# A change to a kernel

A Trainium2 kernel in raw Bass. Each change is traced through the code before it is run; then its result is given, and at the end why.

## The inputs

From the reference program:

~~~python
D_MODEL = 1024
BATCH = 1
SEQ = 512
DEPTH = 2
DEC_BATCH = 8
DEC_SEQ = 4
PAST_LEN = 2048
PAGE_SIZE = 128
HEAD_DIM = 64
A_HEADS = 4
B_HEADS = 6
C_HEADS = 6
A_W = A_HEADS * HEAD_DIM
B_W = B_HEADS * HEAD_DIM
C_W = C_HEADS * HEAD_DIM
MIX_W = A_W + B_W + C_W
CHUNK = 128
PATTERNS = ((128, 1), (512, 4), (2048, 16))
MAX_WINDOW = 2048
QBLK = 128
ROT_DIM = HEAD_DIM // 4
ROPE_THETA = 500000.0
CONV_W = 4
DELTA_CHUNK = 64
N_GROUPS = 4
EXP_PER_GROUP = 8
N_EXPERTS = N_GROUPS * EXP_PER_GROUP
TOP_K = 2
D_EXPERT = 256
MOE_TOKEN_BLOCK = 1024
EPS = 1e-6
PROJ_SIZES = (A_W, A_W, B_W, B_W, B_W, C_W, C_W, C_W, C_W, C_HEADS, C_HEADS)
PROJ_W = 2 * A_W + 3 * B_W + 4 * C_W + 2 * C_HEADS
kernel_name = 'hymba_gmlp_dilated_gdn_hmoe_step'
_drawn_inputs = setup_inputs
def setup_inputs(seed: int = 0) -> dict:
    key = jax.random.key(seed)
    ks = jax.random.split(key, 24)
    f32 = jnp.float32
    win_rows = min(MAX_WINDOW, PAST_LEN)
    def nrm(k, shape, scale):
        return jax.random.normal(k, shape, f32) * scale
    dt = jnp.exp(jax.random.uniform(ks[13], (DEPTH, C_HEADS), f32, math.log(1e-3), math.log(1e-1)))
    return {
        'x_prompt': nrm(ks[0], (BATCH, SEQ, D_MODEL), 1.0),
        'x_sample': nrm(ks[1], (DEC_BATCH, DEC_SEQ, D_MODEL), 1.0),
        'cache_win_k': nrm(ks[2], (DEPTH, DEC_BATCH, win_rows, B_HEADS, HEAD_DIM), 1.0),
        'cache_win_v': nrm(ks[3], (DEPTH, DEC_BATCH, win_rows, B_HEADS, HEAD_DIM), 1.0),
        'state_conv': nrm(ks[4], (DEPTH, DEC_BATCH, CONV_W - 1, 3 * C_W), 1.0),
        'state_delta': nrm(ks[5], (DEPTH, DEC_BATCH, C_HEADS, HEAD_DIM, HEAD_DIM), 0.1),
        'norm1_g': 1.0 + nrm(ks[6], (DEPTH, D_MODEL), 0.1),
        'w_in': nrm(ks[7], (DEPTH, D_MODEL, PROJ_W), D_MODEL ** -0.5),
        'a_vnorm_g': 1.0 + nrm(ks[8], (DEPTH, A_W), 0.1),
        'a_ws': nrm(ks[9], (DEPTH, A_HEADS, CHUNK, CHUNK), CHUNK ** -0.5),
        'a_bs': 1.0 + nrm(ks[10], (DEPTH, A_HEADS, CHUNK), 0.1),
        'c_conv_w': nrm(ks[11], (DEPTH, CONV_W, 3 * C_W), 0.5),
        'c_a_log': jnp.log(jax.random.uniform(ks[12], (DEPTH, C_HEADS), f32, 1.0, 16.0)),
        'c_dt_bias': dt + jnp.log(-jnp.expm1(-dt)),
        'c_norm_g': 1.0 + nrm(ks[14], (DEPTH, HEAD_DIM), 0.1),
        'w_out': nrm(ks[15], (DEPTH, MIX_W, D_MODEL), MIX_W ** -0.5),
        'norm2_g': 1.0 + nrm(ks[16], (DEPTH, D_MODEL), 0.1),
        'w_group': nrm(ks[17], (DEPTH, D_MODEL, N_GROUPS), D_MODEL ** -0.5),
        'w_router': nrm(ks[18], (DEPTH, D_MODEL, N_EXPERTS), D_MODEL ** -0.5),
        'w1': nrm(ks[19], (DEPTH, N_EXPERTS, D_MODEL, D_EXPERT), D_MODEL ** -0.5),
        'w3': nrm(ks[20], (DEPTH, N_EXPERTS, D_MODEL, D_EXPERT), D_MODEL ** -0.5),
        'w2': nrm(ks[21], (DEPTH, N_EXPERTS, D_EXPERT, D_MODEL), D_EXPERT ** -0.5),
        'final_g': 1.0 + nrm(ks[22], (D_MODEL,), 0.1),
    }
def setup_inputs(seed=0):
    import zlib
    import numpy as np
    out = dict(_drawn_inputs(seed))
    spreads = {}
    factors = {}
    for name, (base, spread) in spreads.items():
        noise = np.random.default_rng([zlib.crc32(name.encode()), seed]).standard_normal(out[name].shape)
        drawn = base * np.exp(spread * noise) if base else spread * noise
        out[name] = __import__('jax').numpy.asarray(drawn.astype(out[name].dtype))
    for name, factor in factors.items():
        out[name] = (out[name] * factor).astype(out[name].dtype)
    return out
~~~

## The kernel

This version passes the check below. Parts that the changes do not touch are left out, as marked.

~~~python
from contextlib import ExitStack
import numpy as np
import concourse.bass as bass
from concourse import mybir
F32 = mybir.dt.float32
U32 = mybir.dt.uint32
I32 = mybir.dt.int32
ALU = mybir.AluOpType
ACT = mybir.ActivationFunctionType
AX = mybir.AxisListType.X
DEPTH, D, SEQ, DB, DS, PAST = 2, 1024, 512, 8, 4, 2048
NP, KT = SEQ // 128, D // 128
# ... lines 13 to 15 left out
HD, AH, BH, CH = 64, 4, 6, 6
AW, BW, CW = AH * HD, BH * HD, CH * HD
# ... lines 18 to 28 left out
BK, BV, CZ, PW = BQ + BW, BQ + 2 * BW, BQ + 3 * BW, BQ + 3 * BW + CW
# ... lines 30 to 35 left out
def constants():
# ... lines 37 to 40 left out
    same = blk[:, None] == blk[None, :]
    t["ident"] = np.eye(128)
# ... lines 43 to 101 left out
    at, parts, n = {}, [], 0
    for k, v in t.items():
        v = np.asarray(v, f)
        at[k] = (n, v.shape[0], v.shape[1])
# ... lines 106 to 112 left out
BATCHES = (slice(0, NT - 2), slice(NT - 2, NT))
# ... lines 114 to 119 left out
    at = len(SIDE_POINTS) * t + SIDE_POINTS.index(point)
    return [n for n in range(NSIDE) if n * points // NSIDE == at]
def side_jobs(n):
# ... lines 123 to 128 left out
    return a, v + ([("S", i)] if i < STEPS else [])
def schedule():
# ... lines 131 to 145 left out
    for t in range(NT):
# ... lines 147 to 165 left out
        if t < NP:
# ... lines 167 to 172 left out
            for m, b in enumerate((32, 64)):
                a += [("T", t, b), ("Y", t, b)]
                side(6 + 2 * m)
                v += [("X", t, b)]
                side(7 + 2 * m)
        v += [("u", t)]
        a += [("wT", t, c) for c in range(2 if t < NP else 1)]
        v += [("qdT", t)]
# ... lines 181 to 187 stand in the diff
    for G in range(2):
        for g in range(3):
            a += [("kd", G, b, g) for b in range(4)]
            a += [("kr", G, b, g) for b in range(4)]
        v += [("sd", G), ("sr", G), ("sn", G)]
        v += [("ov", 0)] if G else []
# ... lines 194 to 212 left out
def build(nc, ins, outs, consts_at, h_rows, y_rows):
    c_dram = ins["consts"]
    ctx = ExitStack()
    with ctx:
# ... lines 217 to 225 left out
        work = sb("work", 12 * CW)
        small = sb("small", 600)
        state = sb("state", CW)[:, :]
# ... lines 229 to 238 left out
        ident = const("ident")
# ... lines 240 to 283 left out
        N_, NT_, U_, T_, Y_, aT_, kb_, rw_, qd_, kd_, N2_, N2T_ = (c1(CW) for _ in range(12))
        Sp_ = state
        BIG_ = [work[0:2 * NS, at:at + DB * HD] for at in (3 * CW, 6 * CW, 6 * CW + DB * HD)]
        NN_, KD2_ = work[0:2 * NS, 11 * CW:11 * CW + 192], work[0:2 * NS, 11 * CW + 192:12 * CW]
        A32_, A64_, N4_, N4T_ = (c2(CW) for _ in range(4))
        S4_ = ring[:, 2 * SLOT:2 * SLOT + 3 * DB * HD]
        E_, ET_ = (c2(CW) for _ in range(2))
        KZ_ = c2(CH * 128).rearrange("p (h n) -> p h n", h=CH)
        KQ_ = c2(2 * CW)
        WS_ = KQ_[:, 192:384]
        dec2_ = KQ_[:, 384:384 + 3 * DB].rearrange("p (g b) -> p g b", g=3)
        Sg_ = c2(CW)
# ... lines 296 to 298 left out
        O_ = c2(CW)
# ... lines 300 to 382 left out
        class Signals:
            def __init__(self, L):
                self.layer = L
                def signal(name):
                    return ctx.enter_context(nc.semaphore(f"{name}_{L}"))
                self.act_filled = signal("act_filled")
                self.act_drained = signal("act_drained")
# ... lines 390 to 399 left out
                self.silu_done = signal("silu_done")
                self.tail_copied = signal("tail_copied")
                self.vn_ready = signal("vn_ready")
                self.rope_done = signal("rope_done")
                self.gate_asked = signal("gate_asked")
                self.gate_got = signal("gate_got")
# ... lines 406 to 411 stand in the diff
                self.sprob_got = signal("sprob_got")
                self.mix_ready = signal("mix_ready")
                self.probs_asked = signal("probs_asked")
                self.probs_ready = signal("probs_ready")
                self.qblk_ready = signal("qblk_ready")
                self.sprob_ready = signal("sprob_ready")
# ... lines 418 to 437 left out
        V_AT = {k: i for i, k in enumerate(v_jobs)}
        assert len(A_AT) == len(a_jobs) and len(V_AT) == len(v_jobs)
# ... lines 440 to 445 left out
        def v_bank(n):
            return psum[4 + n % 4]
        def hd(ap, n=CH):
            return ap.rearrange("p (h n) -> p h n", h=n)
# ... lines 450 to 458 left out
        def win_cols(L, slot, at, c0, n, pitch=None, to=0):
# ... lines 460 to 505 left out
        per = [0, 0, 0, 0]
# ... lines 507 to 541 left out
        def _(sp):
# ... lines 543 to 546 left out
            def used_up(n):
# ... lines 548 to 551 left out
                if n < 14:
# ... lines 553 to 555 left out
                    return s.vec_filled, V_AT[("ov", G)] + 1
                return s.vec_filled, V_AT[("out", n - 14, OUT_ORDER[-1])] + 1
# ... lines 558 to 574 left out
            for L in range(DEPTH):
# ... lines 576 to 584 left out
                sp.wait_ge(s.vec_drained, V_AT[("tail", 2)] + 1)
# ... lines 586 to 593 left out
                sp.wait_ge(s.vec_drained, V_AT[("X", NP - 1, 64)] + 1)
                for g in range(3):
                    sp.dma_start(state_tile(g), layer_of(ins["state_delta"], L)[:, 2 * g:2 * g + 2].rearrange("b h k v -> (h k) b v")).then_inc(state_loaded, 16)
                sp.wait_ge(s.vec_filled, V_AT[("O", STEPS - 1)] + 1)
                sp.wait_ge(pool_stored, (L + 1) * (16 * STORES))
                stream(L, 8)
                sp.wait_ge(s.vec_drained, V_AT[("S4", 2)] + 1)
# ... lines 601 to 672 left out
        def _(pool):
# ... lines 674 to 679 left out
            for L in range(DEPTH):
# ... lines 681 to 696 left out
                pool.wait_ge(s.vec_drained, V_AT[("S", NP - 1, 1)] + 1)
                for hh in range(2):
                    pool.dma_start(layer_of(outs["delta_prompt"], L).rearrange("b (g h) k v -> h k (b g) v", h=2)[hh],
                                   hd(state[64 * hh:64 * hh + 64, :])[:, hh::2, :]).then_inc(pool_stored, 16)
# ... lines 701 to 703 left out
                pool.wait_ge(s.vec_drained, V_AT[("list", 1)] + 1)
# ... lines 705 to 716 left out
                for e in range(NE):
# ... lines 718 to 720 left out
                    pool.wait_ge(s.act_drained, A0 + 2 * e + 2)
# ... lines 722 to 724 left out
        def _(act):
            steps = [0]
            roots, asked = [0], [0]
            def get(label):
                act.wait_ge(s.act_filled, A_AT[label] + 1)
                return a_bank(A_AT[label])
# ... lines 731 to 735 left out
            def enter(L):
                for t in range(NT + 1):
# ... lines 738 to 743 left out
                    if t >= 1:
# ... lines 745 to 747 left out
                        if L < DEPTH:
                            if u >= 2:
                                act.wait_ge(of_layer[L].vec_filled, V_AT[("norm1", u - 2, 1)] + 1)
                            act.wait_ge(row_root, L * NT + u + 1)
                            act.activation(hst[u % 2][0:ROWS[u]], x[0:ROWS[u], u, :], ACT.Copy,
                                           scale=rstd[0:ROWS[u], u:u + 1]).then_inc(of_layer[L].rows_ready, 1)
            for L in range(DEPTH):
# ... lines 755 to 758 left out
                act.activation(taps, bank[:, 0:NCT * 28].rearrange("p (c n) -> p c n", c=NCT), ACT.Copy).then_inc(s.act_drained, 1)
                for i in range(NCT + 1):
                    if i < NCT:
# ... lines 762 to 766 left out
                        if i % 3 == 0:
                            bank = get(("convR", i // 3))
                            for q in range(4):
                                at = 384 * (i // 3) + 96 * q
                                out = act.activation(conv_rows[:, at:at + 96], bank[NS * q:NS * q + NS, 0:96], ACT.Copy)
                            out.then_inc(s.act_drained, 1)
                        bank = get(("convP", i))
                        act.activation(c[:, 3:3 + SEQ], bank[:, 0:SEQ], ACT.Copy).then_inc(s.act_drained, 1)
                        bank = get(("convS", i))
                        act.activation(seqs[:, :, 3:7], bank[:, 0:NS].rearrange("p (b n) -> p b n", b=DB), ACT.Copy).then_inc(s.act_drained, 1)
                        if i == 0:
                            act.wait_ge(s.act_drained, A_AT[("tapsT",)] + 1)
                        act.activation(seqs[:, :, 0:3], taps[:, i, 0:24].rearrange("p (b n) -> p b n", b=DB), ACT.Copy).then_inc(s.conv_in, 1)
                    if i >= 1:
                        j = i - 1
                        act.wait_ge(s.conv_done, j + 1)
                        if j >= 2:
                            act.wait_ge(s.vec_filled, V_AT[("qkvS", j - 2)] + 1)
# ... lines 785 to 791 left out
                where = {"A": ((AU, A_COLS[0]), (AU + A_COLS[0], A_COLS[1])), "B": ((BQ, BW), (BK, BW)), "C": ((BV, BW), (CZ, CW))}
# ... lines 793 to 803 left out
                for piece in "ABC":
                    for t in range(NT):
                        for j, (c, n) in enumerate(where[piece]):
# ... lines 807 to 809 left out
                            if t == NP:
                                for q in range(4):
                                    out = act.activation(proj[0:NS, NP, c + n // 4 * q:c + n // 4 * (q + 1)],
                                                         bank[NS * q:NS * q + NS, 0:n // 4], ACT.Copy)
                                out.then_inc(s.act_drained, 1)
                                continue
                            act.activation(proj[0:ROWS[t], t, c:c + n], bank[0:ROWS[t], 0:n], ACT.Copy).then_inc(s.act_drained, 1)
                    if piece == "A":
                        delta_gates()
                act.wait_ge(s.act_drained, A_AT[("C", NT - 1, 1)] + 1)
                act.activation(proj[:, 0:NP, CZ:CZ + CW], proj[:, 0:NP, CZ:CZ + CW], ACT.Silu).then_inc(z_ready, 1)
                act.activation(proj[0:NS, NP, CZ:CZ + CW], proj[0:NS, NP, CZ:CZ + CW], ACT.Silu).then_inc(z_ready, 1)
                def side(t, point):
                    for n in beside(t, point):
                        if n < 6:
                            name, g = ("bq", "bk")[n % 2], n // 2
                            bank = get((name, g))
                            act.activation((qTb, kTb)[n % 2][g], bank[:, 0:SEQ], ACT.Copy).then_inc(s.act_drained, 1)
                            bank = get((name + "s", g))
                            act.activation((qTs, kTs)[n % 2][g], bank[:, 0:NS], ACT.Copy).then_inc(s.act_drained, 1)
# ... lines 830 to 837 left out
                        if 0 <= j < STEPS:
                            keys = 128 * (j % NP + 1)
                            bank = get(("P", j))
                            if j >= 2:
                                act.wait_ge(s.vec_filled, V_AT[("O", j - 2)] + 1)
                            act.activation(probT[j % 2][:, 0:keys], bank[:, 0:keys], ACT.Copy).then_inc(s.act_drained, 1)
                for t in range(NT):
                    r, w = ROWS[t], (64 if t < NP else NS)
                    bank = get(("cg", t))
                    if t < NP:
                        act.activation(ex_cg[:, 0:24], bank[:, 0:24], ACT.Exp).then_inc(s.act_drained, 1)
                    else:
                        act.activation(ex_cg[0:r, 0:12], bank[0:r, 0:12], ACT.Exp)
                        act.activation(ex_cg[:, 12:60], bank[:, 12:60], ACT.Exp).then_inc(s.act_drained, 1)
                    for label, dst in (("D", E_), ("DT", ET_)):
                        bank = get((label, t))
                        act.activation(dst[0:r, 0:CH * w], bank[0:r, 0:CH * w], ACT.Exp).then_inc(s.act_drained, 1)
                    def out(label, dst, n=CW, rr=r):
                        bank = get(label)
                        act.activation(dst[0:rr, 0:n], bank[0:rr, 0:n], ACT.Copy).then_inc(s.act_drained, 1)
# ... lines 858 to 861 left out
                    if t < NP:
# ... lines 863 to 868 left out
                            root(o_ss)
                        side(t, 5)
                        for m, b in enumerate((32, 64)):
                            out(("T", t, b), T_)
                            out(("Y", t, b), Y_)
                            side(t, 6 + 2 * m)
# ... lines 875 to 881 stand in the diff
                        bank = get(("wT", t, 0))
                        root(o_ss)
                        act.activation(ET_[:, 0:192].rearrange("p (g n) -> p g n", g=3)[:, :, 0:NS],
                                       bank[:, 0:3 * NS].rearrange("p (g n) -> p g n", g=3), ACT.Copy).then_inc(s.act_drained, 1)
                act.wait_ge(s.vec_drained, V_AT[("S4", 2)] + 1)
                for g in range(3):
                    act.dma_start(layer_of(outs["delta_sample"], L)[:, 2 * g:2 * g + 2].rearrange("b h k v -> (h k) b v"), state_tile(g)).then_inc(state_stored, 16)
                for G in range(2):
                    for g in range(3):
                        for i, (name, dst, cols) in enumerate((("kd", keys_d, 384), ("kr", keys_r, 512))):
                            if g >= 1:
                                act.wait_ge(s.keys_used, 4 * G + 2 * (g - 1) + i + 1)
                            elif G == 1:
                                act.wait_ge(s.vec_filled, V_AT[(("sd", "sr")[i], 0)] + 1)
                            for b in range(4):
                                bank = get((name, G, b, g))
                                act.activation(dst[b], bank[:, 0:cols], ACT.Copy).then_inc(s.act_drained, 1)
# ... lines 899 to 902 left out
                for t in range(NT):
                    for h in range(2):
                        bank = get(("mixT", t, h))
                        ks = mix_tiles(t, h)
                        act.activation(hT[:, ks[0]:ks[0] + len(ks), 128 * t:128 * t + ROWS[t]],
                                       bank[:, 0:len(ks) * ROWS[t]].rearrange("p (k n) -> p k n", k=len(ks)), ACT.Copy).then_inc(s.act_drained, 1)
# ... lines 909 to 914 left out
                for i, t in enumerate(OUT_ORDER):
                    r = ROWS[t]
                    act.wait_ge(s.vec_drained, V_AT[("out", 1, t)] + 1)
# ... lines 918 to 929 left out
                def silu(k, rnd):
                    act.wait_ge(s.vec_filled, rnd * (2 * EUN) + (V0 + 2 * k + 2))
                    act.activation(gate_act[k % 2], v_bank(V0 + 2 * k + 1)[:, 0:128], ACT.Silu).then_inc(s.act_gated, 1)
                def hidden_out(k, rnd):
                    act.wait_ge(s.act_filled, rnd * (2 * EUN) + (A0 + 2 * k + 1))
                    act.activation(hidT[k % 2], a_bank(A0 + 2 * k)[:, 0:128], ACT.Copy).then_inc(s.act_drained, 1)
                def result_out(k, rnd):
                    act.wait_ge(s.act_filled, rnd * (2 * EUN) + (A0 + 2 * k + 2))
                    act.wait_ge(rows_stored[k % 3], L * (16 * per_buffer[k % 3]) + rnd * (16 * EUN // 3) + 16 * (k // 3) + 16)
                    act.activation(rows_out[k % 3], a_bank(A0 + 2 * k + 1)[:, :], ACT.Copy).then_inc(s.act_drained, 1)
# ... lines 940 to 960 left out
        def delta_tile(pe, s, t, job, after, tr, side):
            r, w = ROWS[t], (64 if t < NP else NS)
            chunks = [0, 64] if t < NP else [0]
            prompt = t < NP
            LE, GT = (const("le"), const("gt")) if prompt else (const("le4"), const("gt4"))
            def each(label, lhs, rhs, n=w, of_heads=range(CH)):
                bank, done = job(label)
                for h in of_heads:
                    for c in chunks:
                        mm = pe.matmul(bank[c:c + w, n * h:n * h + n], lhs(h, c), rhs(h, c), start=True, stop=True)
# ... lines 971 to 976 stand in the diff
            mm = pe.matmul(bank[0:r, 0:CH], LE, g, start=True, stop=True)
            pe.matmul(bank[0:r, CH:2 * CH], GT, g, start=True, stop=True)
            if prompt:
                for c in range(2):
                    mm = pe.matmul(bank[:, 12 + 6 * c:18 + 6 * c], const(f"ch{c}"), g, start=True, stop=True)
# ... lines 982 to 988 left out
            for label, src in (("qT", qkv[0:r, t, 0:CW]), ("kT", qkv[0:r, t, CW:2 * CW]), ("bT", kb_[0:r])):
                bank, done = job((label, t))
                for gg in range(3):
                    mm = tr(bank[:, r * gg:r * gg + r], src[:, 128 * gg:128 * gg + 128])
                mm.then_inc(done, 1)
            side(0)
            after(("bT", t))
            kq = KQ_[:, 0:6 * r].rearrange("p (g m n) -> p g m n", g=3, m=2)
# ... lines 997 to 1000 left out
            each(("AA", t), lambda h, c: kqc(h, c, 0), kTc)
            for i, hs in enumerate((range(0, 4), range(4, 6))):
                bank, done = job((f"AT{i}", t))
                for h in hs:
                    for c in chunks:
                        mm = pe.matmul(bank[c:c + w, 2 * w * (h - hs[0]):2 * w * (h - hs[0] + 1)].rearrange("p (m n) -> p m n", m=2),
                                       kTc(h, c), kqc(h, c, slice(0, 2)), start=True, stop=True)
# ... lines 1008 to 1010 left out
            each(("N2", t), of(NT_), of(N_))
            each(("N2T", t), of(N_), of(NT_))
            side(2)
            after(("N2", t))
            after(("N2T", t))
            if prompt:
                each(("N4", t), of(N2T_), of(N2_))
                each(("N4T", t), of(N2_), of(N2T_))
            each(("M1", t), of(N2_), of(U_))
            side(3)
            after(("M1", t))
            if prompt:
                after(("N4", t))
                each(("N8", t), of(N4T_), of(N4_))
                each(("M2", t), of(N4_), of(U_))
                side(4)
                after(("M2", t))
                after(("N8", t))
                each(("M3", t), of(N2_), of(U_))
# ... lines 1030 to 1040 stand in the diff
            each(("u", t), of(U_), lambda h, c: qkv[c:c + w, t, 2 * CW + 64 * h:2 * CW + 64 * h + 64], n=64)
            for ci, c in enumerate(chunks):
                bank, done = job(("wT", t, ci))
                for h in range(CH):
                    mm = pe.matmul(bank[64 * (h % 2):64 * (h % 2) + 64, w * (h // 2):w * (h // 2) + w],
                                   rw_[c:c + w, 64 * h:64 * h + 64], U_[c:c + w, w * h:w * h + w], start=True, stop=True)
                mm.then_inc(done, 1)
            bank, done = job(("qdT", t))
            for gg in range(3):
                mm = tr(bank[:, r * gg:r * gg + r], qd_[0:r, 128 * gg:128 * gg + 128])
            mm.then_inc(done, 1)
            side(10)
            after(("qdT", t))
# ... lines 1054 to 1079 stand in the diff
                    after(("S", t, ci))
                return
            pe.wait_ge(state_loaded, s.layer * 48 + 48)
            bank, done = job(("wS4",))
            for h in range(CH):
                p, g = 64 * (h % 2), h // 2
                dst = bank[p:p + 64, 64 * g:64 * g + 64].rearrange("p (m b s) -> p m b s", m=2, b=DB)
                src = ET_[p:p + 64, 64 * g:64 * g + 64].rearrange("p (m b s) -> p m b s", m=2, b=DB)
# ... lines 1088 to 1090 left out
            after(("wS4",))
            bank, done = job(("wST",))
            for g in range(3):
                mm = tr(bank[0:64, 128 * g:128 * g + 128], WS_[:, 64 * g:64 * g + 64])
# ... lines 1095 to 1097 left out
            for h in range(CH):
                mm = pe.matmul(bank[0:NS, 64 * h:64 * h + 64], aT_[0:NS, NS * h:NS * h + NS], N_[0:NS, 64 * h:64 * h + 64], start=True, stop=True)
            mm.then_inc(done, 1)
            for g in range(3):
                pe.wait_ge(s.expand_ready, g + 1)
                bank, done = job(("S4", g))
                for m in range(2):
                    rows = slice(NS * m, NS * m + NS)
# ... lines 1106 to 1108 left out
        def _(pe):
            def job(label):
                if label in A_AT:
                    n = A_AT[label]
                    if n >= 4:
                        pe.wait_ge(s.act_drained, n - 3)
                    return a_bank(n), s.act_filled
                n = V_AT[label]
                if n >= 4:
                    pe.wait_ge(s.vec_drained, n - 3)
                return v_bank(n), s.vec_filled
            def after(label):
                if label in A_AT:
                    pe.wait_ge(s.act_drained, A_AT[label] + 1)
                else:
                    pe.wait_ge(s.vec_drained, V_AT[label] + 1)
            def arrived(L, n):
                pe.wait_ge(slot_full[HOME[n]], L * SLOT_TOTAL[HOME[n]] + full_at[n])
            def tr(out, in_, start=True):
                r = in_.shape[0]
                return pe.transpose(out, in_, ident[0:r, 0:r])
# ... lines 1130 to 1133 left out
            for L in range(DEPTH):
                s = of_layer[L]
                if L:
                    pe.wait_ge(of_layer[L - 1].act_drained, A0 + 2 * NE)
# ... lines 1138 to 1140 left out
                for c in range(NCT):
                    mm = tr(bank[:, 28 * c:28 * c + 28], state_rows[:, 128 * c:128 * c + 128])
                mm.then_inc(done, 1)
                for t in range(NT):
                    pe.wait_ge(s.rows_ready, t + 1)
                    r = ROWS[t]
                    for h in range(2):
                        bank, done = job(("norm1", t, h))
                        for k in range(4):
                            mm = tr(bank[:, k * r:k * r + r], hst[t % 2][0:r, 4 * h + k::KT])
                        mm.then_inc(done, 1)
                after(("norm1", NT - 1, 1))
# ... lines 1153 to 1159 left out
                for i in range(NCT + 2):
                    if i < NCT:
# ... lines 1162 to 1171 left out
                        if i % 3 == 0:
                            after(("convR", n))
                        bank, done = job(("convS", i))
                        tr(bank[:, 0:NS], conv_rows[:, 128 * i:128 * i + 128]).then_inc(done, 1)
                    if i >= 2:
# ... lines 1177 to 1179 left out
                        for t in range(NP):
                            mm = tr(bank[:, 128 * t:128 * t + 128], sil[j % 2][:, 128 * t:128 * t + 128])
                        mm.then_inc(done, 1)
                        bank, done = job(("qkvS", j))
                        tr(bank[0:NS, 0:128], sil[j % 2][:, SEQ:NTOK]).then_inc(done, 1)
                pe.wait_ge(s.tail_copied, NCT)
                for i in range(3):
                    bank, done = job(("tail", i))
                    for c in range(3):
                        mm = tr(bank[0:27, 128 * c:128 * c + 128], tail[:, 3 * i + c, :])
                    mm.then_inc(done, 1)
                def spatial_gating():
                    pe.wait_ge(mlp_params, L * 48 + 48)
                    bank, done = job(("wsT",))
                    for h in range(AH):
                        mm = tr(bank[:, 128 * h:128 * h + 128], ws_raw[:, h, :])
                    mm.then_inc(done, 1)
                    after(("wsT",))
# ... lines 1198 to 1201 left out
                    after(("rep",))
# ... lines 1203 to 1206 left out
                    after(("ws4",))
# ... lines 1208 to 1216 left out
                for p, piece in enumerate("ABC"):
# ... lines 1218 to 1221 left out
                    parts = {"A": (ringv(n, 0, 524)[:, :, 0:A_COLS[0]], ringv(n, 0, 524)[:, :, A_COLS[0]:524]), "B": (ringv(n, 0, 768)[:, :, 0:384], ringv(n, 0, 768)[:, :, 384:768]),
# ... lines 1223 to 1234 left out
                def side(t, point):
                    for n in beside(t, point):
                        if n < 6:
# ... lines 1238 to 1243 left out
                            tr(bank[:, 0:NS], proj[0:NS, NP, c + 128 * g:c + 128 * g + 128]).then_inc(done, 1)
# ... lines 1245 to 1299 left out
                def probs_across(G):
# ... lines 1301 to 1310 left out
                    tr(bank[0:NS, 0:128], sprob[G][:, 896:928]).then_inc(done, 1)
# ... lines 1312 to 1457 left out
                def hidden_across(k, rnd):
                    pe.wait_ge(s.vec_drained, rnd * (2 * EUN) + (V0 + 2 * k + 2))
                    pe.wait_ge(s.act_drained, rnd * (2 * EUN) + (A0 + 2 * k - 3))
                    pe.sem_inc(aside, 1)
                    pe.transpose(a_bank(A0 + 2 * k)[:, 0:128], hid[k % 2], ident).then_inc(s.act_filled, 1)
                def down(k, rnd):
                    w2 = down_home(k).rearrange("p (j d) -> p j d", j=2)
                    pe.wait_ge(s.down_full[k % 4], rnd * (16 * EUN // 4) + 16 * (k // 4 + 1))
                    pe.wait_ge(s.act_drained, rnd * (2 * EUN) + (A0 + 2 * k + 1))
# ... lines 1467 to 1492 left out
                with pe.If(over > CAP):
                    pe.wait_ge(s.act_drained, A0 + 2 * NE)
# ... lines 1495 to 1518 left out
        def delta_names(t):
            r, w = ROWS[t], (64 if t < NP else NS)
            prompt = t < NP
            m = ("gtc", "lec", "idc", "nlow16", "nup16") if prompt else ("gt4", "le4", "ident", "nlow4", "nup4")
            q, k, v = (qkv[0:r, t, CW * i:CW * i + CW] for i in range(3))
            return r, w, prompt, [const(n)[0:r, 0:w] for n in m], q, k, v, CH * w
        def delta_prepare(dve, s, t, then):
            r, w, prompt, (gtc, lec, idc, nlow, nup), q, k, v, ew = delta_names(t)
            then(dve.tensor_tensor(hd(qkv[0:r, t, 0:2 * CW], 12), hd(qkv[0:r, t, 0:2 * CW], 12), inner(l2[0:r, t, :], 64), ALU.mult))
# ... lines 1528 to 1531 left out
            dve.tensor_tensor(hd(kb_[0:r]), hd(k), bt, ALU.mult).then_inc(s.delta_in, 1)
            gb = inner(decay[0:r, t, :], w)
            dve.tensor_tensor(hd(N2_[0:r, 0:ew]), mid(gtc, CH), gb, ALU.mult).then_inc(s.delta_in, 1)
            dve.tensor_tensor(hd(N2T_[0:r, 0:ew]), mid(lec, CH), gb, ALU.mult).then_inc(s.delta_in, 1)
            dve.tensor_tensor(hd(v), hd(v), bt, ALU.mult)
        def delta_norm(dve, s, t, then, inv_root):
            r = ROWS[t]
            dve.wait_ge(z_ready, s.layer * 2 + 2)
            o = O_[0:r, :]
            then(dve.tensor_tensor(Sg_[0:r, :], o, o, ALU.mult))
            then(dve.tensor_reduce(o_ss[0:r, :], hd(Sg_[0:r, :]), AX, ALU.add))
            then(dve.tensor_scalar(o_ss, o_ss, 1.0 / HD, EPS, ALU.mult, ALU.add))
            inv_root(o_ss)
            then(dve.tensor_tensor(hd(o), hd(o), inner(o_ss[0:r, :], HD), ALU.mult))
            then(dve.tensor_tensor(hd(o), hd(o), mid(c_gain[0:r, :], CH), ALU.mult))
            z = proj[0:r, t, CZ:CZ + CW]
# ... lines 1548 to 1552 left out
        def delta_vec(dve, s, t, then, get, kept, inv_root, side):
            r, w, prompt, (gtc, lec, idc, nlow, nup), q, k, v, ew = delta_names(t)
            dve.wait_ge(s.delta_in, 3 * t + 3)
            dve.wait_ge(s.act_drained, A_AT[("cg", t)] + 1)
            dve.tensor_tensor(hd(rw_[0:r]), hd(kb_[0:r]), inner(ex_cg[0:r, 0:CH], 64), ALU.mult)
            dve.tensor_tensor(hd(qd_[0:r]), hd(q), inner(ex_cg[0:r, 0:CH], 64), ALU.mult)
            dve.tensor_tensor(hd(kd_[0:r]), hd(k), inner(ex_cg[0:r, CH:2 * CH], 64), ALU.mult).then_inc(s.delta_w, 1)
            kq = KQ_[:, 0:6 * r].rearrange("p (g m n) -> p g m n", g=3, m=2)
            bank = get(("qT", t))
            kept(dve.tensor_copy(kq[:, :, 1, :], hd(bank[:, 0:3 * r], 3)))
            bank = get(("kT", t))
            for hh in range(2):
                p = slice(64 * hh, 64 * hh + 64)
                ins = dve.tensor_copy(KZ_[p, hh::2, 0:r], hd(bank[p, 0:3 * r], 3))
            kept(ins)
            bank = get(("bT", t))
            kept(dve.tensor_copy(kq[:, :, 0, :], hd(bank[:, 0:3 * r], 3)))
            side(0)
            dve.wait_ge(s.act_drained, A_AT[("DT", t)] + 1)
            bank = get(("AA", t))
            kept(dve.tensor_tensor(T_[0:r, 0:ew], bank[0:r, 0:ew], E_[0:r, 0:ew], ALU.mult), ("AA", t))
            A = hd(T_[0:r, 0:ew])
            dve.tensor_tensor(hd(N_[0:r, 0:ew]), A, mid(nlow, CH), ALU.mult)
            if prompt:
                dve.tensor_tensor(hd(A32_), A, mid(const("low32"), CH), ALU.mult)
                dve.tensor_tensor(hd(A64_), A, mid(const("low64"), CH), ALU.mult)
            for i, (h0, h1) in enumerate(((0, 4), (4, 6))):
                bank = get((f"AT{i}", t))
                pair = bank[0:r, 0:2 * w * (h1 - h0)].rearrange("p (h m n) -> p h m n", h=h1 - h0, m=2)
                e = hd(ET_[0:r, 0:ew])[:, h0:h1, :]
                dve.tensor_tensor(hd(NT_[0:r, 0:ew])[:, h0:h1, :], pair[:, :, 0, :], e, ALU.mult)
                kept(dve.tensor_tensor(hd(aT_[0:r, 0:ew])[:, h0:h1, :], pair[:, :, 1, :], e, ALU.mult), (f"AT{i}", t))
            then(dve.tensor_tensor(hd(NT_[0:r, 0:ew]), hd(NT_[0:r, 0:ew]), mid(nup, CH), ALU.mult))
            dve.tensor_tensor(hd(aT_[0:r, 0:ew]), hd(aT_[0:r, 0:ew]), mid(lec, CH), ALU.mult)
            dve.tensor_tensor(hd(U_[0:r, 0:ew]), hd(NT_[0:r, 0:ew]), mid(idc, CH), ALU.add).then_inc(s.delta_w, 1)
            dve.wait_ge(s.delta_w, 2 * t + 2)
            side(1)
            def copy(label, dst):
                bank = get(label)
                kept(dve.tensor_copy(dst, bank[0:dst.shape[0], 0:dst.shape[1]]), label)
            def more(label, op=ALU.add):
                bank = get(label)
                kept(dve.tensor_tensor(U_[0:r, 0:ew], U_[0:r, 0:ew], bank[0:r, 0:ew], op), label)
            copy(("N2T", t), N2T_[0:r, 0:ew])
            side(2)
            if prompt:
                copy(("N4T", t), N4T_)
            more(("M1", t))
            side(3)
            if prompt:
# ... lines 1603 to 1608 left out
                for m, b in enumerate((32, 64)):
                    side(6 + 2 * m)
                    more(("X", t, b), ALU.subtract)
                    side(7 + 2 * m)
                delta_prepare(dve, s, t + 1, then)
            else:
# ... lines 1615 to 1626 stand in the diff
                        p = slice(64 * hh, 64 * hh + 64)
# ... lines 1628 to 1634 stand in the diff
                kept(dve.tensor_copy(ET_[:, 0:192].rearrange("p (g n) -> p g n", g=3)[:, :, NS:2 * NS],
                                     bank[:, 0:3 * NS].rearrange("p (g n) -> p g n", g=3)))
                for m in range(2):
                    dve.tensor_copy(KD2_[NS * m:NS * m + NS, :].rearrange("p (g v) -> p g v", g=3),
                                    kd_[0:NS, :].rearrange("p (g m v) -> p g m v", g=3, m=2)[:, :, m, :])
                    dve.tensor_copy(dec2_[64 * m:64 * m + 64], ex_cg[64 * m:64 * m + 64, 12:60].rearrange("p (g m b) -> p g m b", g=3, m=2)[:, :, m, :])
# ... lines 1641 to 1643 left out
                for m in range(2):
                    one = [x.rearrange("p (g m v) -> p g m v", g=3, m=2)[:, :, m, :] for x in (E_[0:NS], bank[0:NS, 0:CW])]
                    ins = dve.tensor_tensor(NN_[NS * m:NS * m + NS].rearrange("p (g v) -> p g v", g=3), one[0], one[1], ALU.subtract)
                then(ins)
                dve.tensor_tensor(N_[0:NS, :], E_[0:NS, :], bank[0:NS, 0:CW], ALU.subtract).then_inc(s.delta_state, 1)
# ... lines 1649 to 1651 left out
                kept(dve.tensor_copy(O_[0:NS, :], bank[NS:2 * NS, 0:CW]), ("wST",))
# ... lines 1653 to 1657 left out
                kept(dve.tensor_tensor(O_[0:NS, :], O_[0:NS, :], bank[0:NS, 0:CW], ALU.add))
# ... lines 1659 to 1662 left out
                dve.wait_ge(s.vec_drained, V_AT[("S4", 2)] + 1)
# ... lines 1664 to 1668 left out
        def route_masks(dve, s, g, then):
# ... lines 1670 to 1682 left out
            dve.tensor_tensor(glog[:, ts, 0:NG], logit[:, ts, 0:NG], inner(ga[:, ts], NG), ALU.subtract).then_inc(s.route_asked, 1)
# ... lines 1684 to 1686 left out
            dve.tensor_tensor(p1[:, ts], top[:, ts, 1], top[:, ts, 0], ALU.subtract).then_inc(s.route_asked, 1)
# ... lines 1688 to 1724 left out
        def route_weights(dve, s, g, then):
# ... lines 1726 to 1738 left out
            dve.tensor_tensor(w2_[:, :, ts], p2[:, :, ts], f2[:, :, ts], ALU.subtract)
# ... lines 1740 to 1744 left out
        def _(dve):
# ... lines 1746 to 1750 left out
            def get(label):
                dve.wait_ge(s.vec_filled, V_AT[label] + 1)
                return v_bank(V_AT[label])
            def kept(ins, label=None):
                ins.then_inc(s.vec_drained, 1)
                if label is not None:
                    dve.wait_ge(s.vec_drained, V_AT[label] + 1)
# ... lines 1758 to 1795 left out
            for L in range(DEPTH):
# ... lines 1797 to 1846 left out
                dve.wait_ge(s.act_drained, A_AT[("A", NT - 1, 1)] + 1)
# ... lines 1848 to 1892 left out
                dve.wait_ge(s.act_drained, A_AT[("B", NT - 1, 1)] + 1)
# ... lines 1894 to 1911 left out
                dve.wait_ge(s.act_drained, A_AT[("C", NT - 1, 1)] + 1)
# ... lines 1913 to 1941 left out
                for G in range(2):
                    if G == 0:
                        then(dve.memset(qblk, 0.0))
                        dve.wait_ge(s.act_drained, A_AT[("bks", 2)] + 1)
# ... lines 1946 to 1969 left out
                dve.wait_ge(s.vec_drained, V_AT[("oT", 1)] + 1)
# ... lines 1971 to 1998 left out
                for i, t in enumerate(OUT_ORDER):
                    if i == NT - 1:
                        dve.wait_ge(s.vec_drained, V_AT[("logit", OUT_ORDER[i - 2])] + 1)
# ... lines 2002 to 2019 left out
                dve.wait_ge(s.vec_drained, V_AT[("logit", OUT_ORDER[NT - 1])] + 1)
# ... lines 2021 to 2024 left out
                def expert(k, rnd):
                    jobs = rnd * (2 * EUN)
                    dve.wait_ge(s.vec_filled, jobs + (V0 + 2 * k + 1))
                    dve.tensor_tensor(rowsT[k % 2].rearrange("p (k n) -> p k n", k=KT),
                                      v_bank(V0 + 2 * k)[:, :].rearrange("p (k n) -> p k n", k=KT), inner(g2, CAP), ALU.mult).then_inc(s.vec_drained, 1)
                    dve.wait_ge(s.act_gated, rnd * EUN + (k + 1))
                    dve.tensor_tensor(hid[k % 2], gate_act[k % 2], v_bank(V0 + 2 * k + 1)[:, 128:256], ALU.mult).then_inc(s.vec_drained, 1)
# ... lines 2032 to 2070 left out
    table, at = constants()
# ... lines 2072 to 2080 left out
~~~

## The check

Each version is built for the chip and then run in the instruction-level simulator with its race detector on. The run must end, and the outputs must be finite and agree with the reference within bounds. A version can fail by a data race, a semaphore race, a deadlock, NaN or inf, wrong values, a read of memory that it has not written, or a refusal by the build. The simulator fills memory that was never written with NaN and refuses most reads of bytes that still belong to an earlier tile.

## Change 1, to the kernel above

~~~diff
--- before.py
+++ after.py
@@ -181,7 +181,7 @@
         if t < NP:
             side(10)
             for c in range(2):
-                v += [("wS", t, c), ("S", t, c), ("o", t, c)]
+                v += [("S", t, c), ("o", t, c)]
                 side(12 + 2 * c)
         else:
             v += [("wS4",), ("wST",), ("o4",)] + [("S4", g) for g in range(3)]
@@ -406,6 +406,8 @@
                 self.delta_in = signal("delta_in")
                 self.delta_w = signal("delta_w")
                 self.delta_state = signal("delta_state")
+                self.state_read = signal("state_read")
+                self.step_ready = signal("step_ready")
                 self.expand_ready = signal("expand_ready")
                 self.keys_used = signal("keys_used")
                 self.sprob_asked = signal("sprob_asked")
@@ -875,7 +877,7 @@
                             side(t, 7 + 2 * m)
                         for c in range(2):
                             bank = get(("wT", t, c))
-                            act.activation(hd(ET_, 3)[:, :, 64 * c:64 * c + 64], hd(bank[:, 0:3 * 64], 3), ACT.Copy).then_inc(s.act_drained, 1)
+                            act.activation(hd(KQ_, 3)[:, :, 192 * c:192 * c + 64], hd(bank[:, 0:3 * 64], 3), ACT.Copy).then_inc(s.act_drained, 1)
                         for point in (10, 12, 14):
                             side(t, point)
                     else:
@@ -971,6 +973,8 @@
                 mm.then_inc(done, 1)
             def of(buf):
                 return lambda h, c: buf[c:c + w, w * h:w * h + w]
+            def turned_at(buf, h, c):
+                return buf[64 * (h % 2):64 * (h % 2) + 64, 128 * (h // 2) + c:128 * (h // 2) + c + 64]
             pe.wait_ge(s.delta_in, 3 * t + 3)
             bank, done = job(("cg", t))
             g = decay[0:r, t, :]
@@ -1030,11 +1034,18 @@
                 side(5)
                 after(("M3", t))
                 for b, A in ((32, A32_), (64, A64_)):
-                    each(("T", t, b), of(U_), lambda h, c: ident[c:c + w, c:c + w])
-                    each(("Y", t, b), of(A), of(U_))
+                    bank, done = job(("T", t, b))
+                    for gg in range(3):
+                        mm = tr(bank[:, 128 * gg:128 * gg + 128], U_[:, 128 * gg:128 * gg + 128])
+                    mm.then_inc(done, 1)
+                    bank, done = job(("Y", t, b))
+                    for c in chunks:
+                        for h in range(CH):
+                            mm = pe.matmul(turned_at(bank, h, c), A[c:c + w, w * h:w * h + w], U_[c:c + w, w * h:w * h + w], start=True, stop=True)
+                    mm.then_inc(done, 1)
                     side(b // 16 + 4)
                     after(("Y", t, b))
-                    each(("X", t, b), of(T_), of(Y_))
+                    each(("X", t, b), lambda h, c: turned_at(T_, h, c), lambda h, c: turned_at(Y_, h, c))
                     side(b // 16 + 5)
                     after(("X", t, b))
             pe.wait_ge(s.delta_w, 2 * t + 2)
@@ -1054,26 +1065,20 @@
             after(("wT", t, len(chunks) - 1))
             if prompt:
                 for ci, c in enumerate(chunks):
-                    def state_of(h):
-                        return state[:, 64 * h:64 * h + 64]
-                    bank, done = job(("wS", t, ci))
-                    for h in range(CH):
-                        mm = pe.matmul(bank[c:c + 64, 64 * h:64 * h + 64],
-                                       ET_[:, 128 * (h // 2) + c:128 * (h // 2) + c + 64],
-                                       state_of(h), start=True, stop=True)
-                    mm.then_inc(done, 1)
                     o_bank, o_done = job(("o", t, ci))
-                    for h in range(CH):
-                        pe.matmul(o_bank[c:c + 64, 64 * h:64 * h + 64], KQ_[:, 128 * (h // 2) + c:128 * (h // 2) + c + 64],
-                                  state_of(h), start=h == 0, stop=False)
-                    after(("wS", t, ci))
+                    for gg in range(3):
+                        mm = pe.matmul(o_bank[:, 128 * gg:128 * gg + 128], KQ_[:, 256 * gg + 128 * ci:256 * gg + 128 * ci + 128],
+                                       state[:, 128 * gg:128 * gg + 128], start=gg == 0, stop=False)
+                    mm.then_inc(s.state_read, 1)
+                    q = 64 - c
+                    pe.wait_ge(s.step_ready, 2 * t + ci + 1)
                     bank, done = job(("S", t, ci))
                     for h in range(CH):
                         mm = pe.matmul(bank[64 * (h % 2):64 * (h % 2) + 64, 64 * h:64 * h + 64],
                                        kd_[c:c + 64, 64 * h:64 * h + 64], N_[c:c + 64, 64 * h:64 * h + 64], start=True, stop=True)
                     mm.then_inc(done, 1)
                     for h in range(CH):
-                        mm = pe.matmul(o_bank[c:c + 64, 64 * h:64 * h + 64], aT_[c:c + 64, 64 * h:64 * h + 64],
+                        mm = pe.matmul(o_bank[q:q + 64, 64 * h:64 * h + 64], aT_[c:c + 64, 64 * h:64 * h + 64],
                                        N_[c:c + 64, 64 * h:64 * h + 64], start=False, stop=h == CH - 1)
                     mm.then_inc(o_done, 1)
                     side(12 + 2 * ci)
@@ -1615,12 +1620,13 @@
                 delta_norm(dve, s, t - 1, then, inv_root)
             copy(("u", t), E_[0:r])
             if prompt:
-                copy(("qdT", t), KQ_[:, 0:CW])
+                bank = get(("qdT", t))
+                kept(dve.tensor_copy(hd(KQ_, 3)[:, :, 64:192], hd(bank[:, 0:CW], 3)))
                 side(10)
                 for ci in range(2):
-                    c = slice(64 * ci, 64 * ci + 64)
-                    bank = get(("wS", t, ci))
-                    kept(dve.tensor_tensor(N_[c, :], E_[c, :], bank[c, 0:CW], ALU.subtract))
+                    c, q = slice(64 * ci, 64 * ci + 64), slice(64 - 64 * ci, 128 - 64 * ci)
+                    dve.wait_ge(s.state_read, 2 * t + ci + 1)
+                    dve.tensor_tensor(N_[c, :], E_[c, :], v_bank(V_AT[("o", t, ci)])[c, 0:CW], ALU.subtract).then_inc(s.step_ready, 1)
                     then(dve.tensor_tensor(hd(Sg_), hd(state), inner(ex_cg[:, 12 + 6 * ci:18 + 6 * ci], 64), ALU.mult))
                     bank = get(("S", t, ci))
                     for hh in range(2):
@@ -1628,7 +1634,7 @@
                         ins = dve.tensor_tensor(hd(state[p, :])[:, hh::2, :], hd(Sg_[p, :])[:, hh::2, :], hd(bank[p, 0:CW])[:, hh::2, :], ALU.add)
                     kept(ins, ("S", t, ci))
                     bank = get(("o", t, ci))
-                    kept(dve.tensor_copy(O_[c, :], bank[c, 0:CW]))
+                    kept(dve.tensor_copy(O_[c, :], bank[q, 0:CW]))
                     side(12 + 2 * ci)
             else:
                 bank = get(("qdT", t))
~~~

### Trace

1. The diff in order.
 - Schedule: `("wS", t, c)` leaves the vector job list, so each chunk has `("S", t, c), ("o", t, c)`. Indices and banks `4 + n % 4` shift.
 - Signals: `state_read` and `step_ready` per layer.
 - ACT: prompt `wT` goes to `KQ_` columns `192*c : 192*c+64` of each 256-column group, instead of `ET_`.
 - PE: `turned_at(buf, h, c)` selects partitions `64*(h%2)` and columns `128*(h//2)+c`.
 - PE: `T` becomes three 128x128 transposes; `Y` is written in the turned layout; `X` reads turned `T_` and `Y_`.
 - PE: `wS` is merged into the `o` bank with three 128-row matmuls; the `aT_` products land at `q = 64 - c`.
 - DVE: `qdT` goes to `KQ_` columns 64:192 per group; `N_` is computed from the `o` bank; `O_` is read from `bank[q]`.

2. Job order. Let `V_AT[("S", t, c)] = n`, so `o` is n+1. PE calls `job(("o"...))` first, which waits `vec_drained >= n-2`, meaning job n-3, the previous user of that bank, is drained. `S` then waits n-3. Fills are counted in the order `mm.then_inc(done, 1)` for `S`, then `mm.then_inc(o_done, 1)`, matching n, n+1. DVE drains `S`, then `o`. The extra `vec_drained` of the old `wS` has gone along with its job, so the counts agree.

3. New semaphores. At t=0, ci=0 PE raises `state_read` to 1; DVE waits `2*0+0+1 = 1`, subtracts and raises `step_ready` to 1; PE waits 1. At t=2, ci=1 both use 6, and at t=3, ci=1 both use 8. The sample tile uses neither. Each layer has its own pair. Could the handshake hang? DVE passes `side(10)` before its wait, and PE passes `side(10)` before the `o` products, so neither needs a later job of the other.

4. `KQ_` layout and initialisation. It has 768 columns, three groups of 256. ACT fills 0:64 and 192:256; DVE fills 64:192 from a 128-column group of `qdT`. Together they cover every column, and the writes are disjoint. PE runs `after(("qdT", t))` and `after(("wT", t, len(chunks) - 1))` before reading. Do ACT's writes overrun the earlier `kq` readers? `get(("wT", t, c))` follows a PE increment issued after `AA`, `AT0` and `AT1`, and the TensorE page states that matmuls complete in program order. DVE's next overwrite needs `("qT", t+1)`, after the `o` matmuls. Closed.

5. Merged product. For ci=0 the stationary slice `256*gg : 256*gg+128` is [w chunk 0 | q chunk 0], so bank rows 0:64 hold wS and 64:128 hold qS. For ci=1 the slice starts at 128: [q chunk 1 | w chunk 1], so wS is in 64:128 and qS in 0:64. DVE reads `[c]` and later `[q]`, both correct. The old code multiplied all 128 rows of `state` for each head, which relies on zeros off the diagonal. The update lines write `hd(state[p, :])[:, hh::2, :]` only, which keeps that. One 128-column matmul per pair gives the same sums.

6. Accumulation bits. `start=gg == 0` clears the bank over four quadrants; gg=1 and gg=2 overwrite columns whose bits are clear. The `aT_` matmuls with `start=False` add at rows q, where bits are set. DVE's read in the middle of the group is allowed by the Trainium skill's PSUM page when it is synchronised, and `state_read` on the last matmul followed by `step_ready` before any further write synchronises it. No PE write reaches that bank meanwhile. The single PSUM input of the subtraction is legal.

7. `N_`, `E_`, `state` hazards. `E_` is read before `step_ready`; the next exp into `E_` needs PE's `("D", t+1)`, issued after that wait. `state` is rewritten after `("S", t, ci)` is filled, later than the state reads. The next chunk's read follows `after(("S", t, ci))`. `O_[c]` copied from `bank[q]` moves 64 partitions within one copy, one PSUM input. These hold.

8. Values of `T`, `Y`, `X`. The transpose places `U[c+i, 64h+j]` at partition `64*(h%2)+j`, column `128*(h//2)+c+i`, which is `turned_at(T_, h, c)` holding the transposed block. `Y` writes the block product at the same place; all 128 rows and 384 columns are covered. `X` multiplies turned by turned and writes `bank[c:c+w, ...]` as before. The arithmetic is right, and `after(("Y", t, b))` covers both copies, since `T` is drained before `Y`.

9. Array tiles of `Y`. Before, `each` read rows c and wrote partitions c: row tile 0 wrote quadrants 0-1 and row tile 64 wrote quadrants 2-3 of a bank. Now the operands start at c and the output at `64*(h%2)`. With c=0, h=4 writes partitions 0:64 and h=5 writes 64:128, both from row tile 0. Next, c=64, h=0 writes partitions 0:64 of the same bank from row tile 64. Is there a wait between? The loop has none; only the last matmul increments.

10. Array tiles of `X`. `each` runs h outside c. h=0: row tile 0 writes partitions 0:64, then 64:128. h=1: operands start at partition 64, so row tile 64 writes 0:64, then 64:128, of the same bank. h=2 returns to row tile 0. Thus row tiles alternate into one bank and quadrant for all six heads, with no semaphore between. Does queue order close it? The PSUM page says different row tiles cannot access one bank at once, leaves the ordering to software, and reports `PSUM_COLLISION` for such writes at four or more columns; each output here has 64. The TensorE page describes matmuls on different row groups running concurrently, starting about 4 ns apart. In-order completion does not separate their write streams. Distinct columns do not help, since the conflict is by bank and quadrant.

11. Do other changed matmuls share it? `wT` and `S` each have one c per bank, so one row tile. In `o`, the first three use all rows, and the `aT_` group uses row tile c only after the `step_ready` wait. Only `Y` and `X` mix row tiles, at every prompt tile and both b.

12. Weighing. The data flow, counts and layouts are sound. The remaining fault is unordered writes by two row tiles into one bank, met first in `Y` at t=0, b=32, and again in `X`. The old block-aligned layout and zero-padded operands avoided it. Whether the simulator's detector reports conflicts within TensorE is not shown, which leaves a real chance of a pass. The forecast is a PSUM bank conflict.

Verdict before the run: it fails with a data race (chance of passing: 42 in 100).

### Result

The version failed with a data race.

~~~text
PsumBankConflict: PSUM bank conflict (core 0): PE WRITE(bank3) and the earlier PE WRITE(bank3) both use PSUM bank 3, partitions 0-31, and nothing orders them: the earlier instruction is PE instruction #860 and engine PE is only synchronized with PE instructions through #852. PSUM collision: two Tensor Engine matmuls from different row tiles (stationary operands at SBUF partitions 0 and 64, tiling mode 64x64) write the same PSUM bank quadrant (partitions 0-63 and 0-63) without ordering. The PE array runs different row tiles of one tiling mode concurrently; on trn2 this is NRT error 1004 (PSUM_COLLISION) at 4 or more fp32 columns per matmul and silently wrong sums at 1-2 columns.
Prior Instruction I-4191 :  PE Matmult out=[dt.float32@bank3_set+256:[[512, 64], [1, 64]]] in=[dt.float32@work_set+1024:[[4608, 64], [1, 64]], dt.float32@ring_set+12544:[[18432, 64], [1, 64]]] start_tensor_calc=True stop_tensor_calc=True tile_size=(64, 64) tile_position=(0, 0) 
Current Instruction I-4193 :  PE Matmult out=[dt.float32@bank3_set+64:[[512, 64], [1, 64]]] in=[dt.float32@work_set+295680:[[4608, 64], [1, 64]], dt.float32@ring_set+1191936:[[18432, 64], [1, 64]]] start_tensor_calc=True stop_tensor_calc=True tile_size=(64, 64) tile_position=(64, 0) 
~~~

## Trying a fix

Step 9 found this in `Y`: I-4191 is h=4, c=0, row tile 0; I-4193 is h=0, c=64, row tile 64. Both write bank 3, partitions 0-63, with no wait. Step 10's `X` needs the same ordering, with its heads grouped by parity.

~~~diff
--- before.py
+++ after.py
@@ -409,4 +409,5 @@
                 self.state_read = signal("state_read")
                 self.step_ready = signal("step_ready")
+                self.row_tile = signal("row_tile")
                 self.expand_ready = signal("expand_ready")
                 self.keys_used = signal("keys_used")
@@ -1043,8 +1044,19 @@
                         for h in range(CH):
                             mm = pe.matmul(turned_at(bank, h, c), A[c:c + w, w * h:w * h + w], U_[c:c + w, w * h:w * h + w], start=True, stop=True)
+                        if c == 0:
+                            mm.then_inc(s.row_tile, 1)
+                            pe.wait_ge(s.row_tile, 4 * t + b // 16 - 1)
                     mm.then_inc(done, 1)
                     side(b // 16 + 4)
                     after(("Y", t, b))
-                    each(("X", t, b), lambda h, c: turned_at(T_, h, c), lambda h, c: turned_at(Y_, h, c))
+                    bank, done = job(("X", t, b))
+                    for hh in range(2):
+                        for h in range(hh, CH, 2):
+                            for c in chunks:
+                                mm = pe.matmul(bank[c:c + w, w * h:w * h + w], turned_at(T_, h, c), turned_at(Y_, h, c), start=True, stop=True)
+                        if hh == 0:
+                            mm.then_inc(s.row_tile, 1)
+                            pe.wait_ge(s.row_tile, 4 * t + b // 16)
+                    mm.then_inc(done, 1)
                     side(b // 16 + 5)
                     after(("X", t, b))
~~~

Each bank of `Y` and `X` now takes one row tile, waits for its last matmul, then takes the other. `row_tile` counts 1 to 4 per prompt tile, matching `4 * t + b // 16 - 1` and `4 * t + b // 16`; PE alone raises and awaits it. Job fills stay unchanged. Two more semaphores and the untested read of an open `o` group are the remaining risks, so a pass is likely but not certain. Chance of passing: 85 in 100.

The patched version stopped with an error in the simulator.

~~~text
RuntimeError: Attempt to read from psum tensor bank4 but that data is in the middle of an accumulation group. 
~~~

### A second try, on top of the first

The bank 3 conflict no longer shows: the run now ends with a refused read of bank4, a fault the first one hid. The message names no instruction. It fits the merged `o` product: its three matmuls and the first five `aT_` matmuls carry `stop=False`, yet DVE subtracts from `v_bank(V_AT[("o", t, ci)])` right after `state_read`. Step 6 found this legal by the hardware rule, but the simulator refuses it. Here the read is to meet a closed group. The repair closes each state product, and DVE copies the qS rows `bank[q]` into `O_[c, :]` before `step_ready`. The `aT_` products then form closed groups of their own on rows `c`, whose wS values have been consumed, and DVE adds them to `O_`. Adding a stop alone would leave the `aT_` matmuls accumulating into a closed group, which nothing printed shows the simulator accepting. Both chunks take the same lines.

~~~diff
--- before.py
+++ after.py
@@ -1081,7 +1081,6 @@
                     for gg in range(3):
                         mm = pe.matmul(o_bank[:, 128 * gg:128 * gg + 128], KQ_[:, 256 * gg + 128 * ci:256 * gg + 128 * ci + 128],
-                                       state[:, 128 * gg:128 * gg + 128], start=gg == 0, stop=False)
+                                       state[:, 128 * gg:128 * gg + 128], start=True, stop=True)
                     mm.then_inc(s.state_read, 1)
-                    q = 64 - c
                     pe.wait_ge(s.step_ready, 2 * t + ci + 1)
                     bank, done = job(("S", t, ci))
@@ -1091,6 +1090,6 @@
                     mm.then_inc(done, 1)
                     for h in range(CH):
-                        mm = pe.matmul(o_bank[q:q + 64, 64 * h:64 * h + 64], aT_[c:c + 64, 64 * h:64 * h + 64],
-                                       N_[c:c + 64, 64 * h:64 * h + 64], start=False, stop=h == CH - 1)
+                        mm = pe.matmul(o_bank[c:c + 64, 64 * h:64 * h + 64], aT_[c:c + 64, 64 * h:64 * h + 64],
+                                       N_[c:c + 64, 64 * h:64 * h + 64], start=True, stop=True)
                     mm.then_inc(o_done, 1)
                     side(12 + 2 * ci)
@@ -1639,4 +1638,5 @@
                     c, q = slice(64 * ci, 64 * ci + 64), slice(64 - 64 * ci, 128 - 64 * ci)
                     dve.wait_ge(s.state_read, 2 * t + ci + 1)
+                    dve.tensor_copy(O_[c, :], v_bank(V_AT[("o", t, ci)])[q, 0:CW])
                     dve.tensor_tensor(N_[c, :], E_[c, :], v_bank(V_AT[("o", t, ci)])[c, 0:CW], ALU.subtract).then_inc(s.step_ready, 1)
                     then(dve.tensor_tensor(hd(Sg_), hd(state), inner(ex_cg[:, 12 + 6 * ci:18 + 6 * ci], 64), ALU.mult))
@@ -1647,5 +1647,5 @@
                     kept(ins, ("S", t, ci))
                     bank = get(("o", t, ci))
-                    kept(dve.tensor_copy(O_[c, :], bank[q, 0:CW]))
+                    kept(dve.tensor_tensor(O_[c, :], O_[c, :], bank[c, 0:CW], ALU.add))
                     side(12 + 2 * ci)
             else:
~~~

Every read of the `o` bank now meets closed groups. The subtraction's `step_ready` follows the copy in DVE order, so PE overwrites rows `c` only after both reads, and the `S` fill orders the later add after the copy. Job counts are unchanged. The sum is qS plus the `aT_` product, as before. Remaining risks are left-out readers of `O_`, now written slightly earlier, and a further hidden fault. Chance of passing: 84 in 100.

The patched version passed the check.

The pass confirms both orderings of row tiles and that the `o` bank may be read once its groups are closed; the version was not run on a chip. The waits on `row_tile` cure the conflict and keep the turned layout, giving up overlap of the two row tiles. The `o` repair gives up adding qS and the `aT_` products in PSUM: DVE makes one more copy, and an addition replaces a copy. The first try ran the waits on `row_tile` without the `o` repair; no run tested the `o` repair without those waits, or the waits in `Y` and in `X` apart.

## Why change 1 failed

The rule for the first fault is in the PSUM page of the Trainium skill: different row tiles of one tiling mode may not write one bank and quadrant unordered. Before the change, `each(("Y", t, b), of(A), of(U_))` and `each(("X", t, b), of(T_), of(Y_))` sent row tile c to partitions c, hence to different quadrants. A chip would be harmed: the outputs are 64 columns wide, and the page records error 1004 from four columns up.

The second fault is against a rule of the check, not of the chip. Here the simulator refuses a read of data that is in the middle of an accumulation group, while the same page allows such a read when it is synchronised. Before the change `wS` had a bank and closed groups of its own, and DVE read `o` only after `stop=h == CH - 1`.

The trace in hindsight. Step 9 decided the first failure, and step 10 finds the same conflict in `X`, which the patched version orders too but no run reported.

Step 12 is false in "zero-padded operands avoided it": for `Y` and `X` the old operands were the plain 64-row slices of `of(A)`, `of(U_)`, `of(T_)` and `of(Y_)`, and only the match of row tile and output partitions protected them.

Step 6 argues the read in the middle of the group from the chip's rule alone. It does not ask whether the simulator accepts it, and the first try's run shows that it does not. So "The remaining fault" in step 12 overlooks a second cause of failure under this check.

The first result also settles what step 12 left open: the detector does report conflicts within TensorE.

To carry over. When a change moves matmul outputs to other partitions, list for each bank the stationary start partition and the output quadrants. Two row tiles of one tiling mode writing one bank and quadrant need a wait or an explicit drain between them, even on the one TensorE queue and at different columns. When a change reads a bank earlier, check also that its accumulation group is closed: the simulator can refuse what the chip allows.
